# A change to a kernel

A Trainium2 kernel in raw Bass. Each change is traced through the code before it is run; then its result is given, and at the end why.

## The inputs

From the reference program:

~~~python
D_MODEL = 1024
BATCH = 1
SEQ = 512
DEPTH = 1
DEC_BATCH = 8
DEC_SEQ = 4
PAST_LEN = 2048
PAGE_SIZE = 128
EPS = 1e-6
N_MEM = 256
POOL_WINDOWS = (2, 4, 8, 16)
POOL_GROUP = 128
POOL_WIDTH = POOL_GROUP * len(POOL_WINDOWS)
POOL_HIST = max(POOL_WINDOWS) - 1
MLA_HEADS = 8
Q_LORA = 384
KV_LORA = 256
QK_NOPE = 64
QK_ROPE = 32
V_HEAD = 64
ROPE_BASE = 10000.0
ATTN_BLOCK = 128
X_HEADS = 4
X_HEAD_DIM = 128
X_WIDTH = X_HEADS * X_HEAD_DIM
N_BRANCH = 3
SPLITS = (POOL_WIDTH, Q_LORA, KV_LORA, QK_ROPE, X_WIDTH)
IN_WIDTH = sum(SPLITS) + N_BRANCH * D_MODEL
PEER_HEADS = 8
N_KEYS = 128
N_EXPERTS = N_KEYS * N_KEYS
PEER_QDIM = 256
PEER_HALF = PEER_QDIM // 2
PEER_TOPK = 16
PEER_CHUNK = 128
kernel_name = 'pool_mla_memory_peer_hybrid_step'
~~~

The reference program's inputs, by name, type and shape:

~~~text
x_prompt: float32 [1, 512, 1024]
x_sample: float32 [8, 4, 1024]
cache_kv_latent: float32 [1, 160, 128, 256]
cache_k_rope: float32 [1, 160, 128, 32]
state_pool: float32 [1, 8, 15, 512]
cache_mem_k: float32 [1, 8, 256, 4, 128]
cache_mem_v: float32 [1, 8, 256, 4, 128]
page_table: int32 [8, 16]
mem_prompt: float32 [1, 256, 1024]
attn_norm: float32 [1, 1024]
w_in: float32 [1, 1024, 4768]
q_norm: float32 [1, 384]
kv_norm: float32 [1, 256]
w_q_up: float32 [1, 384, 8, 96]
w_uk: float32 [1, 256, 8, 64]
w_uv: float32 [1, 256, 8, 64]
w_pool_grp: float32 [1, 4, 128, 128]
pool_scale: float32 [1, 512]
mem_norm: float32 [1, 1024]
w_mem_k: float32 [1, 1024, 4, 128]
w_mem_v: float32 [1, 1024, 4, 128]
w_pool_out: float32 [1, 512, 1024]
w_mla_out: float32 [1, 512, 1024]
w_x_out: float32 [1, 512, 1024]
w_o: float32 [1, 1024, 1024]
ffn_norm: float32 [1, 1024]
w_peer_q: float32 [1, 1024, 8, 256]
peer_k1: float32 [1, 128, 128]
peer_k2: float32 [1, 128, 128]
peer_u: float32 [1, 16384, 1024]
peer_v: float32 [1, 16384, 1024]
final_norm: float32 [1024]
~~~

## The kernel

This version passes the check below. Parts that the changes do not touch are left out, as marked.

~~~python
from contextlib import ExitStack
from itertools import chain as joined
import concourse.bass as bass
from concourse import mybir
from concourse.bass import DynSlice, IndirectOffsetOnAxis
ALU = mybir.AluOpType
ACT = mybir.ActivationFunctionType
F32 = mybir.dt.float32
U32 = mybir.dt.uint32
AX_X = mybir.AxisListType.X
P = 128
D = 1024
DK = D // P
EPS = 1e-6
NS = 32
NB = 8
TS = 4
SEQ = 512
NT = NS + SEQ
# ... lines 20 to 25 left out
H = 8
NOPE, ROPE, VD = 64, 32, 64
QD = NOPE + ROPE
QL, KL = 384, 256
XH, XD = 4, 128
PAGES, PAGE = 16, 128
PGRP = 2
LATW = KL + ROPE
OFF_U, OFF_CQ, OFF_CKV, OFF_KR, OFF_QX, OFF_G = 0, 512, 896, 1152, 1184, 1696
EH, NKEY, TOPK = 8, 128, 16
RING = 12
QUADS = P // 4
QJ = 2 * EH
# ... lines 39 to 48 left out
STREAM = [("qkv", 0, 256), ("qkv", 256, 256), ("qkv", 512, 160),
          ("u", 0, 256), ("u", 256, 256), ("qx", 0, 256), ("qx", 256, 256),
          ("mk", 0, 256), ("mk", 256, 256), ("mv", 0, 256), ("mv", 256, 256)]
WRING = 4
# ... lines 53 to 57 left out
        elif what in ("u", "qx"):
# ... lines 59 to 74 left out
    return out + [("v", TILES - 1, n) for n in range(NS)]
ORDER = gather_order()
# ... lines 77 to 104 stand in the diff
    def advance(self, tick):
        while self.done < len(TICKS) and TICKS[self.done] <= tick:
            next(self.units)
            self.done += 1
# ... lines 109 to 116 left out
    for n, (kind, q, h, _) in enumerate(ATT):
# ... lines 118 to 123 left out
def hybrid_step(nc, x_prompt, x_sample, cache_lat, cache_kr, state_pool, cache_mk, cache_mv, page_table,
# ... lines 125 to 128 left out
    with ExitStack() as ctx:
        sem = lambda name: ctx.enter_context(nc.semaphore(name))
        ARENA = 207 * 1024
        arena = ctx.enter_context(nc.sbuf_tensor("arena", [P, ARENA // 4], F32))
        bank = ctx.enter_context(nc.psum_tensor("bank", [P, 8, 512], F32))
        def at(kb, shape, dt=F32):
            n = 1
            for s in shape:
                n *= s
            a = int(kb * 256)
            assert a == kb * 256 and a + n <= ARENA // 4, (kb, shape)
            v = arena[:, a:a + n]
            if dt != F32:
                v = v.bitcast(dt)
            if len(shape) > 1:
                names = "abcd"[:len(shape)]
                v = v.rearrange(f"p ({' '.join(names)}) -> p {' '.join(names)}",
                                **{n: s for n, s in zip(names, shape)})
            return v
# ... lines 148 to 160 left out
        pagetab = at(4.25, [P], mybir.dt.int32)
# ... lines 162 to 169 left out
        xnT = at(20, [DK, NT])
        pyT = at(37, [4, NT])
        moT = at(45.5, [4, NT])
        xoT = at(54, [4, NT])
        qxT = at(62.5, [4, NT])
        qT = at(71, [H, NT])
        cT = at(88, [2, NT])
        krT = at(92.25, [NT])
        cqkv = at(94.5, [TILES, 672])
# ... lines 179 to 191 left out
        qnT = at(164.75, [3, NT])
        qtm = at(147.75, [2, 768])
        dT = at(155.75, [PG, NT])
        wpool = at(171.5, [PG, P])
        psum_a = at(164.75, [SEQ + HIST])
        psum_b = at(167, [SEQ + HIST])
        ssum_a = at(169.25, [NB, HIST + TS])
        ssum_b = at(170, [NB, HIST + TS])
        wukT = at(45.5, [H, KL])
        qlat = at(6, [2, NB, H, TS])
# ... lines 202 to 221 stand in the diff
        rmax, nm, alpha, psm = (at(104.65625 + 0.0625 * i, [STEPS]) for i in range(4))
        rnew, nmn, psn, lsum, lrec = (at(104.90625 + 0.0078125 * i, [2]) for i in range(5))
# ... lines 224 to 229 left out
        kT = at(115.75, [H, SEQ])
        vtm = at(131.75, [4, 512])
        mkT = at(139.75, [XH, MEM])
# ... lines 233 to 241 stand in the diff
        hall_a, hall_b = at(62.5, [2, D]), at(37, [3, D])
        hall = [hall_a[:, 0], hall_a[:, 1], hall_b[:, 0], hall_b[:, 1], hall_b[:, 2]]
        hn_a, hn_b = at(70.5, [2, D]), at(57, [D])
        hn = [hn_a[:, 0], hn_a[:, 1], hn_b, hn_a[:, 0], hn_a[:, 1]]
        hnT = xnT
        sc_a, sc_b = at(78.5, [2, QJ, NKEY]), at(49, [QJ, NKEY])
# ... lines 248 to 279 left out
        ld_const, ld_gain, ld_w, ld_state = sem("ld_const"), sem("ld_gain"), sem("ld_w"), sem("ld_state")
        zeroed = sem("zeroed")
        ld_x = [sem(f"ld_x{i}") for i in range(3)]
        sqrt_done, xs_done, xT_mm, xT_ev = map(sem, ("sqrt_done", "xs_done", "xT_mm", "xT_ev"))
        ld_ring = [sem(f"ld_ring{i}") for i in range(WRING)]
        st_mm, st_ev = sem("st_mm"), sem("st_ev")
        rstd_read, q_sqrt, q_norm_done, kr_done, c_mm, c_ev_d, c_ev_a = map(
            sem, ("rstd_read", "q_sqrt", "q_norm_done", "kr_done", "c_mm", "c_ev_d", "c_ev_a"))
# ... lines 288 to 301 stand in the diff
            sem, ("mt_mm", "mt_ev", "ms_mm", "ms_max", "ms_exp", "mp_mm", "mp_ev", "mo_mm", "mo_ev",
                  "mx_mm", "mx_ev"))
        bank_zero = sem("bank_zero")
# ... lines 305 to 317 stand in the diff
         acc_free, hs_zero, ld_hs) = map(sem, (
            "tk_gap", "tk_exp", "id_next", "idt_mm", "idt_ev", "gelu_done", "w_done", "wt_mm", "z_zero", "z_done",
            "u_free", "v_free", "acc_free", "hs_zero", "ld_hs"))
        f_sqrt, f_out = sem("f_sqrt"), sem("f_out")
        h_in = sem("h_in")
        st_y = sem("st_y")
        stored, st_lat, st_pool = sem("stored"), sem("st_lat"), sem("st_pool")
        dve_chain, act_chain = sem("dve_chain"), sem("act_chain")
        block = ctx.enter_context(nc.Block())
        @block.sync
        def _(sp):
            n_store = 0
            def store(dst, src):
                nonlocal n_store
                n_store += 1
                sp.dma_start(dst, src).then_inc(stored, 16)
            def load_x(i):
                if i >= 3:
                    sp.wait_ge(xT_mm, 2 * (i - 2))
                dst = xin[:, i % 3]
                if i == 0:
                    sp.dma_start(dst[0:NS], x_sample.rearrange("b t d -> (b t) d")).then_inc(ld_x[0], 16)
# ... lines 340 to 378 left out
            sp.dma_start(pagetab[0:1], page_table.rearrange("(a b) n -> a (b n)", a=1)).then_inc(ld_gain, 16)
            sp.dma_start(hist[0:NB * HIST], state_pool[0].rearrange("b t c -> (b t) c")).then_inc(ld_state, 16)
# ... lines 381 to 391 left out
            for dst, src in ((lat_s[0].rearrange("b t c -> (b t) c"), cqkv[0:NS, 0, QL:QL + KL]),
                             (lat_p[0, 0].rearrange("(t p) c -> p t c", p=P), cqkv[:, 1:, QL:QL + KL]),
                             (kr_s[0].rearrange("b t c -> (b t) c"), krp[0:NS, 0, NOPE:QD]),
                             (kr_p[0, 0].rearrange("(t p) c -> p t c", p=P), krp[:, 1:, NOPE:QD])):
                sp.dma_start(dst, src).then_inc(st_lat, 16)
            sp.wait_ge(qu_mm, 2 * TILES)
            sp.dma_start(wpool[:], w_pool_grp[0].rearrange("g c d -> c g d")).then_inc(ld_pool, 16)
            sp.wait_ge(uo_ev, 2)
            for b in range(NB):
                sp.dma_start(pool_s[0, b, HIST - TS:HIST], uout[b * TS:(b + 1) * TS, 0]).then_inc(st_pool, 16)
# ... lines 402 to 487 stand in the diff
                    sp.wait_ge(ps_mm, STEPS)
# ... lines 489 to 504 stand in the diff
            sp.wait_ge(wo_ev, 20)
            for j in range(4):
# ... lines 507 to 515 left out
            sp.wait_ge(st_pool, 16 * (NB + 1))
# ... lines 517 to 519 left out
        def _(pool):
            pool.memset(ss[:], 1.0).then_inc(zeroed, 1)
            pool.memset(cqkv[:, 0], 0.0).then_inc(zeroed, 1)
            pool.memset(krp[:], 0.0).then_inc(zeroed, 1)
            pool.memset(uP[:, :, 0:HIST], 0.0).then_inc(zeroed, 1)
            pool.memset(eps[:], EPS).then_inc(zeroed, 1)
# ... lines 526 to 552 stand in the diff
                if s >= RING:
# ... lines 554 to 568 left out
        def _(pe):
            def turn(dst, src, n):
                return pe.transpose(dst, src, eye[0:n, 0:n])
            def sum_k(dst, lhs, rhs, n):
                for k in range(n):
                    last = pe.matmul(dst, lhs(k), rhs(k), start=(k == 0), stop=(k == n - 1))
                return last
# ... lines 576 to 709 left out
            def att_scores(u):
# ... lines 711 to 713 left out
                dst = bank[:, u % 3, 0:L]
# ... lines 715 to 718 left out
            def att_turn(u):
                L = ATT[u][3]
# ... lines 721 to 748 left out
            for u in range(len(ATT) + 5):
# ... lines 750 to 755 left out
                for g, (_, _, _, end) in enumerate(GROUPS):
                    if u - 5 == end:
# ... lines 758 to 792 stand in the diff
                                     start=False, stop=True)
                if g == HALVES - 1:
                    for c in range(2):
                        for j in range(4):
                            pe.matmul(bank[32 * j:32 * j + 32, 6, w:w + NS],
                                      qlat[:, c, 4 * a + j].rearrange("p h t -> p (h t)"), cnew[:, c],
# ... lines 799 to 830 stand in the diff
                for c in range(2):
                    last = turn(bank[:, 7, c * P:(c + 1) * P], olat[:, c * P:(c + 1) * P], P)
                last.then_inc(po_mm, 1)
# ... lines 834 to 851 left out
            def mem_out(b):
# ... lines 853 to 855 left out
                turn(bank[:, 7, 384:512], smo[:, b % 2], P).then_inc(mx_mm, 1)
# ... lines 857 to 865 left out
            def mem_values(b):
# ... lines 867 to 869 left out
                for m in range(2):
                    for h in range(XH):
                        last = pe.matmul(bank[32 * h:32 * h + TS, 7, 256:256 + XD], smpT[:, m, 32 * h:32 * h + TS],
                                         smem[b % 3][:, 1, m, h * XD:(h + 1) * XD], start=(m == 0), stop=(m == 1))
                last.then_inc(mo_mm, 1)
            def sample():
                pe.wait_ge(pq_ev, QJ)
                pe.wait_ge(sc_ev, QJ)
                page_turns(0)
# ... lines 879 to 899 stand in the diff
                                         wuvs[:, c, h * VD:(h + 1) * VD], start=(c == 0), stop=(c == 1))
# ... lines 901 to 903 left out
                for c in range(4):
                    last = turn(bank[:, 7, c * NS:(c + 1) * NS], osmp[0:NS, c * P:(c + 1) * P], NS)
# ... lines 906 to 922 left out
                pe.wait_ge(mx_ev, NB)
            def part(g):
                c0, w, tiles = PARTS[g]
                mine = slice(c0, c0 + w)
                if g == 1:
                    pe.wait_ge(pq_ev, QJ)
# ... lines 929 to 941 stand in the diff
                for q in range(4):
                    pe.wait_ge(ld_wo[q % 3], 16 * wo_loads(g, q))
                    for t, p in enumerate(tiles):
# ... lines 945 to 947 left out
                        sum_k(bank[0:n, 4 + r % 4, 0:256], lambda k: mgT[:, k, t * P:t * P + n],
                              lambda k: wo[:, q % 3, k], DK).then_inc(wo_mm, 1)
# ... lines 950 to 964 left out
                if g == 0:
                    pe.wait_ge(ld_keys, 32)
                    for a in range(2):
                        last = turn(bank[:, 7, a * P:(a + 1) * P], keys[:, a], P)
# ... lines 969 to 978 stand in the diff
                        pe.wait_ge(pq_ev, QJ * g + i + 1)
                        if i >= 2:
                            pe.wait_ge(sc_ev, QJ * g + i - 1)
                        if g == 0 and i == 0:
                            pe.wait_ge(key_ev, 1)
                        for t, p in enumerate(tiles):
# ... lines 985 to 989 left out
            def turn_ids(p):
# ... lines 991 to 993 left out
                turn(bank[:, 0, 0:P], idF[:, p % 2], P).then_inc(idt_mm, 1)
            def turn_weights(p):
# ... lines 996 to 998 left out
                turn(bank[:, 1, 0:P], wts[:], P).then_inc(wt_mm, 1)
# ... lines 1000 to 1028 left out
        def _(act):
# ... lines 1030 to 1035 left out
            def copy(dst, src, scale=1.0):
                return act.activation(dst, src, ACT.Copy, scale=scale)
# ... lines 1038 to 1112 left out
            for n in range(4):
                act.wait_ge(uk_mm, n + 1)
                copy(wukT[0:NOPE, 2 * n:2 * n + 2].rearrange("p a b -> p (a b)"), bank[0:NOPE, n]).then_inc(uk_ev, 1)
            act.wait_ge(ql_mm, 1)
            for c in range(2):
                src = bank[:, 4].rearrange("p (h c b t) -> p c b h t", h=H, c=2, b=NB)[:, c]
                copy(qlat[:, c], src).then_inc(ql_ev, 1)
# ... lines 1120 to 1123 left out
            def prompt_kv_out(n):
                act.wait_ge(kv_mm, n + 1)
                b = n % 4
                if n < H:
                    dst, r = kT[0:NOPE, n], NOPE
                elif n < H + 4:
                    dst, r = vtm[:, n - H], P
                else:
                    m = n - H - 4
                    dst, r = mkT[:, 2 * m:2 * m + 2].rearrange("p a b -> p (a b)"), P
# ... lines 1134 to 1140 stand in the diff
            for u in range(len(ATT) + 6):
                if u < len(ATT):
# ... lines 1143 to 1149 left out
                if 2 <= u <= len(ATT) + 1:
                    L = ATT[u - 2][3]
# ... lines 1152 to 1154 left out
                    copy(prbT[:, u % 2, 0:L // P].rearrange("p a b -> p (a b)"),
                         bank[:, 3 + u % 2, 0:L]).then_inc(at_te, 1)
                for g, (kind, q, _, end) in enumerate(GROUPS):
                    if u - 5 == end:
                        act.wait_ge(at_xm, g + 1)
# ... lines 1160 to 1174 stand in the diff
                    if n >= 1:
                        act.wait_ge(ms_mm, n)
                    copy(smT[:, 2 * i:2 * i + 2].rearrange("p a b -> p (a b)"), bank[:, 4 + i]).then_inc(mt_ev, 1)
            def sample():
                act.wait_ge(id_next, 2)
# ... lines 1180 to 1200 stand in the diff
                        if g == HALVES - 1:
                            act.activation(probn[:, a], bank[:, 6, w:w + NS], ACT.Exp, scale=MLA_SCALE,
                                           bias=nm[:, s:s + 1], accum_out=psn[:, a:a + 1])
                        act.activation(prob[:, s % 2], bank[:, 6, 0:w], ACT.Exp, scale=MLA_SCALE, bias=nm[:, s:s + 1],
                                       accum_out=psm[:, s:s + 1]).then_inc(ps_exp, 1)
# ... lines 1206 to 1209 left out
                copy(moT[:, :, SEQ:NT], bank[:, 7, 0:4 * NS].rearrange("p (c n) -> p c n", c=4)).then_inc(sot_ev, 1)
                yield
                mem_out(0)
                for n in range(NB + 2):
                    if 1 <= n <= NB:
                        act.wait_ge(mp_mm, n)
                        if n >= 2:
                            act.wait_ge(mo_mm, n - 1)
                        copy(smpT.rearrange("p m r -> p (m r)"), bank[:, 7, 0:2 * P]).then_inc(mp_ev, 1)
# ... lines 1219 to 1233 left out
            def part(g):
                c0, w, tiles = PARTS[g]
                for n in range(MERGE):
                    done = MERGE * g + n
# ... lines 1238 to 1300 left out
            def spread(p):
# ... lines 1302 to 1307 left out
                dst = zw.rearrange("p (j i) c -> p j (i c)", j=4)[:, :, 0:33 * w - 32:33]
# ... lines 1309 to 1342 left out
        def _(dve):
# ... lines 1344 to 1357 left out
            def out_x(i):
                r = NS if i == 0 else P
                for c in range(2):
# ... lines 1361 to 1364 left out
                    dst = xnT[:, 4 * c:4 * c + 4, cols(i)] if i < TILES else \
# ... lines 1366 to 1384 left out
            def rope(dst, src, cos, sin, ta, tb):
# ... lines 1386 to 1400 left out
            for t in range(TILES):
                r = rows(t)
                dve.wait_ge(qu_ev, 2 * (t + 1))
                q = qtm[0:r, t % 2].rearrange("p (h e) -> p h e", h=H)[:, :, NOPE:QD]
                cs = [trig[0:r, t, 16 * k:16 * k + 16].unsqueeze(1).to_broadcast([r, H, 16]) for k in range(2)]
                dve.wait_ge(*((qu_rope, t) if t else (kr_done, 1)))
                rope(q, q, cs[0], cs[1], rot_a[0:r], rot_b[0:r]).then_inc(qu_rope, 1)
            for k, r in enumerate((NS, HIST)):
                dve.wait_ge(uo_mm, k + 1)
                dve.tensor_copy(uout[0:r, k], bank[0:r, 1 + k]).then_inc(uo_ev, 1)
            dve.wait_ge(qt_ev, 2 * TILES)
            for j in range(4):
                mine = slice(32 * j, 32 * j + 32)
                for a in range(2):
                    b = 4 * a + j
                    dve.tensor_copy(qrot[mine, a], qT[NOPE:QD, :, SEQ + b * TS:SEQ + (b + 1) * TS])
            dve.wait_ge(c_ev_a, TILES)
            for j in range(4):
                last = dve.tensor_copy(krn[32 * j:32 * j + 32], krT[NOPE:QD, SEQ:NT])
            last.then_inc(ql_ev, 1)
            dve.wait_ge(hi_ev, 1)
            dve.wait_ge(st_mm, len(UNITS))
            dve.wait_ge(qu_mm, 2 * TILES)
            for g in range(PG):
                n, w = HIST + SEQ, 2 << g
# ... lines 1426 to 1480 left out
            def gather_values(s):
                a, g = s // HALVES, s % HALVES
                dve.wait_ge(pv_mm, s + 1)
                dve.wait_ge(ps_exp, s + 1)
                part = bank[:, 7, 256:512]
                one = slice(s, s + 1)
                if g == 0:
                    if a >= 1:
                        dve.wait_ge(ol_done, a)
                    dve.tensor_copy(lsum[:, a:a + 1], psm[:, one])
                    link(dve.tensor_copy(acc[:], part))
                    dve.sem_inc(pv_ev, 1)
# ... lines 1493 to 1495 left out
                dve.sem_inc(pv_ev, 1)
                if g == HALVES - 1:
                    link(tt(lsum[:, a:a + 1], lsum[:, a:a + 1], psn[:, a:a + 1], ALU.add))
                    link(dve.reciprocal(lrec[:, a:a + 1], lsum[:, a:a + 1]))
                    if a >= 1:
                        dve.wait_ge(po_mm, a)
                    ts(olat[:], acc[:], lrec[:, a:a + 1], None, ALU.mult).then_inc(ol_done, 1)
            def values_out(a):
                dve.wait_ge(po_mm, a + 1)
                for c in range(2):
# ... lines 1506 to 1521 stand in the diff
                dve.wait_ge(so_mm, 1)
                dve.tensor_copy(osmp[0:NS], bank[0:NS, 6]).then_inc(so_ev, 1)
# ... lines 1524 to 1528 left out
                for n in range(NB + 2):
# ... lines 1530 to 1534 left out
                    if 1 <= n <= NB:
# ... lines 1536 to 1538 left out
                        dve.wait_ge(mo_mm, b + 1)
                        if b >= 2:
                            dve.wait_ge(mx_mm, b - 1)
                        ts(smo[:, b % 2], bank[:, 7, 256:256 + XD], mrec[:, b:b + 1], None, ALU.mult).then_inc(mo_ev, 1)
                    yield
# ... lines 1544 to 1550 stand in the diff
                    if g == 1 and n == 0:
                        dve.wait_ge(wo_mm, 8)
# ... lines 1553 to 1558 left out
                    dve.wait_ge(mg_ev, done + 1)
                    yield
                dve.wait_ge(ld_hall, 16 if g == 0 else 48)
                for q in range(4):
                    for t, p in enumerate(tiles):
                        r, n = 8 * g + q * len(tiles) + t, rows((p + 1) % TILES)
                        dve.wait_ge(wo_mm, r + 1)
                        mine = hall[p][0:n, 256 * q:256 * q + 256]
                        tt(mine, mine, bank[0:n, 4 + r % 4, 0:256], ALU.add).then_inc(wo_ev, 1)
# ... lines 1568 to 1594 left out
            def pick(n):
# ... lines 1596 to 1619 left out
                for side, pos, dst in ((0, selaf, e1), (1, selbf, e2)):
                    step(tt(onehot[:], pos.rearrange("p a b -> p (a b)").unsqueeze(2).to_broadcast([P, 32, 16]),
                            iota16.unsqueeze(1).to_broadcast([P, 32, 16]), ALU.is_equal))
                    for h in range(2):
                        mine = onehot[:, 16 * h:16 * h + 16]
# ... lines 1625 to 1629 left out
                mine = slice(32 * q, 32 * q + 32)
# ... lines 1631 to 1655 left out
            def weights(p):
# ... lines 1657 to 1660 left out
                mine = tt(wts[:, 0:w], act_g[:, 0:w], gates[:, p % 2, 0:w], ALU.mult)
# ... lines 1662 to 1720 left out
def shape_constants():
# ... lines 1722 to 1728 left out
    smask = np.full((NS, NB, NS), -1.0e30, f)
# ... lines 1730 to 1757 left out
    for i, shape in enumerate(_OUTS):
# ... lines 1759 to 1762 left out
~~~

## The check

Each version is built for the chip and then run in the instruction-level simulator with its race detector on. The run must end, and the outputs must be finite and agree with the reference within bounds. A version can fail by a data race, a semaphore race, a deadlock, NaN or inf, wrong values, a read of memory that it has not written, or a refusal by the build. The simulator fills memory that was never written with NaN and refuses most reads of bytes that still belong to an earlier tile.

## Change 1, to the kernel above

~~~diff
--- before.py
+++ after.py
@@ -77,28 +77,29 @@
 PLACE = {entry: s for s, entry in enumerate(ORDER)}
 PARTS = ((0, 256, (0, 1)), (256, 288, (2, 3, 4)))
 MERGE = 3 * DK
+MPAIRS = MERGE // 2
 LAG = 4
 HALVES = PAGES // PGRP
 STEPS = 2 * HALVES
-def own_pages(s):
-    mine = [(j, k) for j in range(4) for k in range(PGRP)]
-    return (mine, []) if s < 2 else (mine[0:6], mine[6:])
+ROWS = P // NS
 def background_ticks():
     u0, u1 = PLACE["u", 0, 0], PLACE["u", 1, 0]
-    ticks = [u0 + 3 + 2 * i for i in range(3 * (STEPS + 1))]
-    ticks += [u0 + 106 + 2 * i for i in range(3)]
-    ticks += [u0 + 113 + 9 * i // 4 for i in range(2 * (NB + 2))]
-    ticks += [u0 + 160 + 23 * h // 10 for h in range(2 * MERGE)]
-    ticks += [u1 + 17 + 2 * r for r in range(12)]
-    ticks += [u1 + 43 + 2 * t for t in range(3)]
-    ticks += [u1 + 50 + 5 * t // 2 for t in range(3)]
-    ticks += [u1 + 58 + 14 * j // 5 for j in range(QJ + 2)]
+    ticks = [u0 + 3 + 25 * i // 12 for i in range(3 * (STEPS + 1))]
+    ticks += [u0 + 109 + 2 * i for i in range(3)]
+    ticks += [u0 + 116 + 9 * i // 4 for i in range(2 * (NB + 2))]
+    ticks += [u0 + 162 + 11 * h // 4 for h in range(2 * MERGE)]
+    ticks += [u1 + 38 + 11 * r // 4 for r in range(12)]
+    ticks += [u1 + 73 + 2 * t for t in range(3)]
+    ticks += [u1 + 80 + 5 * t // 2 for t in range(3)]
+    ticks += [u1 + 88 + 4 * j for j in range(QJ + 2)]
     return ticks
 TICKS = background_ticks()
 def wo_loads(g, q):
     return 2 * g + q // 3 + 1 if q % 3 == 0 else g + 1
-def pq_loads(g, j):
-    return (3 if j % 6 < 4 else 2) * g + j // 6 + 1
+def pq_loads(g, jj):
+    return (3 if jj % 3 < 2 else 2) * g + jj // 3 + 1
+def merge_unit(n):
+    return n // 2, n % 2, 2 * (n // 6) + n % 2, n // 2 % 3
 class Background:
     def __init__(self, units):
         self.units, self.done = units, 0
@@ -202,20 +203,20 @@
         qrot = at(8, [2, H, TS])
         krn = at(8.25, [NS])
         cnew = at(8.375, [2, NS])
-        cnewt = at(8.625, [KL])
-        smask = at(9.625, [2, NS])
+        cnewt = at(118, [KL])
+        smask = at(8.625, [2, NS])
         qxs = at(19.25, [XH, NS])
-        paged = [119, 163, 172]
-        lat = [at(a, [4, PGRP, KL]) for a in paged]
-        rop = [at(a + 8, [PGRP, P]) for a in paged]
-        latT = at(105, [4, 2, PGRP * P])
+        paged = [119, 127, 163, 171]
+        lat = [at(a, [PGRP, ROWS, KL]) for a in paged]
+        rop = [at(179 + i, [PGRP, ROWS, ROPE]) for i in range(4)]
+        latT = at(105, [2, PGRP, ROWS, P])
         ropT = at(113, [PGRP * P])
-        prob = at(128, [2, PGRP * P])
-        probT = at(130, [PGRP, P])
-        newT = at(131, [P])
-        probn = at(131.5, [2, NS])
-        acc = at(132, [KL])
-        olat = at(133, [KL])
+        prob = at(183, [2, PGRP * P])
+        probT = at(185, [PGRP * ROWS, NS])
+        probn = at(186, [2, NS])
+        newT = at(186.25, [NS])
+        acc = at(117, [KL])
+        olat = at(116, [KL])
         olatT = at(114, [2, H, NB, TS])
         osmp = at(116, [512])
         wuvs = at(105, [2, 512])
@@ -233,9 +234,9 @@
         prb = at(144, [3, 512])
         prbT = at(150, [2, 4, P])
         otm = at(154, [2, 512])
-        wmg = at(163, [4, 12, P])
+        wmg = at(163, [2, 12, 2 * P])
         wo = at(163, [3, DK, 256])
-        wpq = at(163, [6, DK, P])
+        wpq = at(163, [3, DK, 2 * P])
         mgT = at(105, [DK, 288])
         sig = at(114, [2, 288])
         qp = at(116.25, [2, 288])
@@ -288,14 +289,13 @@
         qu_mm, qu_ev, qu_rope, qt_mm, qt_ev = map(sem, ("qu_mm", "qu_ev", "qu_rope", "qt_mm", "qt_ev"))
         hi_mm, hi_ev, uo_mm, uo_ev, pool_d, pool_mm, pool_ev = map(
             sem, ("hi_mm", "hi_ev", "uo_mm", "uo_ev", "pool_d", "pool_mm", "pool_ev"))
-        ld_pool = sem("ld_pool")
+        ld_pool, rp_ev = sem("ld_pool"), sem("rp_ev")
         uk_mm, uk_ev, ql_mm, ql_ev = map(sem, ("uk_mm", "uk_ev", "ql_mm", "ql_ev"))
-        ld_page = [sem(f"ld_page{i}") for i in range(3)]
-        ld_pagp = [sem(f"ld_pagp{i}") for i in range(3)]
+        ld_page = [sem(f"ld_page{i}") for i in range(4)]
         ld_smem = [sem(f"ld_smem{i}") for i in range(3)]
         ld_wuv = sem("ld_wuv")
-        pt_mm, pt_ev, ps_mm, ps_max, ps_exp, pp_mm, pp_ev, pv_mm, pv_ev, ol_done, po_mm, po_ev = map(
-            sem, ("pt_mm", "pt_ev", "ps_mm", "ps_max", "ps_exp", "pp_mm", "pp_ev",
+        pt_mm, pt_ev, ps_mm, ps_max, ps_exp, pp_ev, pv_mm, pv_ev, ol_done, po_mm, po_ev = map(
+            sem, ("pt_mm", "pt_ev", "ps_mm", "ps_max", "ps_exp", "pp_ev",
                   "pv_mm", "pv_ev", "ol_done", "po_mm", "po_ev"))
         so_mm, so_ev, sot_mm, sot_ev = map(sem, ("so_mm", "so_ev", "sot_mm", "sot_ev"))
         (mt_mm, mt_ev, ms_mm, ms_max, ms_exp, mp_mm, mp_ev, mo_mm, mo_ev, mx_mm, mx_ev) = map(
@@ -305,13 +305,13 @@
         kv_mm, kv_ev, krk_done = sem("kv_mm"), sem("kv_ev"), sem("krk_done")
         (at_mm, at_max, at_exp, at_tm, at_te, at_pv, at_oe, at_xm, at_xe) = map(
             sem, ("at_mm", "at_max", "at_exp", "at_tm", "at_te", "at_pv", "at_oe", "at_xm", "at_xe"))
-        ld_mg, mg0 = ld_ring, [16 * len(range(i, len(STREAM), WRING)) for i in range(4)]
+        ld_mg, mg0 = ld_ring, [16 * len(range(i, len(STREAM), WRING)) for i in range(2)]
         mg_gate, mg_mm, mg_sig, mg_ev = sem("mg_gate"), sem("mg_mm"), sem("mg_sig"), sem("mg_ev")
         ld_wo = [sem(f"ld_wo{i}") for i in range(3)]
         ld_hall, wo_mm, wo_ev = sem("ld_hall"), sem("wo_mm"), sem("wo_ev")
         hn_rep, h_sqrt, h_norm, hT_mm, hT_ev = map(sem, ("hn_rep", "h_sqrt", "h_norm", "hT_mm", "hT_ev"))
         ld_keys, key_mm, key_ev = sem("ld_keys"), sem("key_mm"), sem("key_ev")
-        ld_pq = [sem(f"ld_pq{i}") for i in range(6)]
+        ld_pq = [sem(f"ld_pq{i}") for i in range(3)]
         pq_mm, pq_ev, sc_mm, sc_ev = map(sem, ("pq_mm", "pq_ev", "sc_mm", "sc_ev"))
         land = [sem(f"land{i}") for i in range(RING)]
         (tk_gap, tk_exp, id_next, idt_mm, idt_ev, gelu_done, w_done, wt_mm, z_zero, z_done, u_free, v_free,
@@ -402,86 +402,89 @@
             sp.dma_start(pool_p[0, 0], uout[0:HIST, 1]).then_inc(st_pool, 16)
             sp.wait_ge(qt_mm, 2 * TILES)
             def load_pages(s):
-                i, a, g = s % 3, s // HALVES, s % HALVES
-                if s >= 3:
-                    sp.wait_ge(pv_mm, s - 2)
-                elif s >= 1:
+                i, a, g = s % 4, s // HALVES, s % HALVES
+                if s >= 4:
+                    sp.wait_ge(pv_mm, s - 3)
+                elif s == 0:
                     sp.wait_ge(pq_mm, QJ)
                 for j in range(4):
                     n = (4 * a + j) * PAGES + g * PGRP
-                    ks = [k for jj, k in own_pages(s)[0] if jj == j]
-                    if not ks:
-                        continue
+                    mine = slice(NS * j, NS * j + NS)
                     _, pages = nc.values_load_multi_w_load_instructions(
-                        pagetab[0:1, n:n + len(ks)], engines=[mybir.EngineType.SP], min_val=0,
+                        pagetab[0:1, n:n + PGRP], engines=[mybir.EngineType.SP], min_val=0,
                         max_val=cache_lat.shape[1] - 1)
-                    for k, page in zip(ks, pages):
-                        sp.dma_start(lat[i][:, j, k],
-                                     cache_lat[0][DynSlice(page, 1)].rearrange("a p c -> (a p) c")).then_inc(
+                    for k, page in enumerate(pages):
+                        sp.dma_start(lat[i][mine, k].rearrange("p i c -> p (i c)"),
+                                     cache_lat[0][DynSlice(page, 1)].rearrange("a (p i) c -> (a p) (i c)", i=ROWS)).then_inc(
                             ld_page[i], 16)
-                        sp.dma_start(rop[i][:, k, ROPE * j:ROPE * (j + 1)],
-                                     cache_kr[0][DynSlice(page, 1)].rearrange("a p c -> (a p) c")).then_inc(
+                        sp.dma_start(rop[i][mine, k].rearrange("p i c -> p (i c)"),
+                                     cache_kr[0][DynSlice(page, 1)].rearrange("a (p i) c -> (a p) (i c)", i=ROWS)).then_inc(
                             ld_page[i], 16)
             def load_memory(b):
                 if b < 3:
-                    sp.wait_ge(pv_mm, (STEPS - 2, STEPS - 1, STEPS - 1)[b])
+                    sp.wait_ge(pv_mm, (STEPS - 1, STEPS, STEPS)[b])
                 else:
                     sp.wait_ge(mo_mm, b - 2)
                     sp.wait_ge(mt_mm, 2 * (b - 2))
                 for k, src in enumerate((cache_mk, cache_mv)):
                     sp.dma_start(smem[b % 3][:, k], src[0, b].rearrange("(m p) h e -> p m (h e)", p=P)).then_inc(
                         ld_smem[b % 3], 16)
-            def load_merge(g, n):
-                f, i = n // 3, n % 3
-                if n >= 4:
-                    sp.wait_ge(mg_mm, MERGE * g + n - 3)
+            def load_merge(g, m):
+                f2, i = m // 3, m % 3
+                if m >= 2:
+                    sp.wait_ge(mg_mm, MERGE * g + 2 * m - 2)
                 elif g == 0:
                     sp.wait_ge(pool_mm, 2 * PG)
                     sp.wait_ge(pool_d, PG)
                 else:
-                    sp.wait_ge(mo_mm, (NB - 1, NB, NB, NB - 2)[n])
+                    sp.wait_ge(mo_mm, NB)
                     sp.wait_ge(mt_mm, 2 * NB)
-                c = OFF_G + i * D + f * P
+                c = OFF_G + i * D + 2 * f2 * P
                 wout = (w_pool_out, w_mla_out, w_x_out)[i]
-                sp.dma_start(wmg[:, n % 4, 0:8], w_in[0][:, c:c + P].rearrange("(k p) n -> p k n", p=P)).then_inc(
-                    ld_mg[n % 4], 16)
-                sp.dma_start(wmg[:, n % 4, 8:12],
-                             wout[0][:, f * P:(f + 1) * P].rearrange("(k p) n -> p k n", p=P)).then_inc(
-                    ld_mg[n % 4], 16)
+                sp.dma_start(wmg[:, m % 2, 0:8], w_in[0][:, c:c + 2 * P].rearrange("(k p) n -> p k n", p=P)).then_inc(
+                    ld_mg[m % 2], 16)
+                sp.dma_start(wmg[:, m % 2, 8:12],
+                             wout[0][:, 2 * f2 * P:2 * (f2 + 1) * P].rearrange("(k p) n -> p k n", p=P)).then_inc(
+                    ld_mg[m % 2], 16)
             def load_wo(g, q):
                 if q < 3:
-                    sp.wait_ge(mg_mm, MERGE * g + 22 + q)
+                    sp.wait_ge(mg_mm, MERGE * g + (22, 24, 24)[q])
                 else:
                     sp.wait_ge(wo_mm, 8 * g + len(PARTS[g][2]))
                 sp.dma_start(wo[:, q % 3], w_o[0][:, 256 * q:256 * q + 256].rearrange("(k p) n -> p k n", p=P)).then_inc(
                     ld_wo[q % 3], 16)
-            wq = w_peer_q[0].rearrange("(k p) h (a c) -> p k (h a) c", p=P, a=2)
-            def load_queries(g, j):
-                if j < 6:
-                    sp.wait_ge(wo_mm, 8 * g + (j // 2 + 2) * len(PARTS[g][2]))
-                else:
-                    sp.wait_ge(pq_mm, QJ * g + j - 5)
-                sp.dma_start(wpq[:, (j + 2) % 6], wq[:, :, j]).then_inc(ld_pq[j % 6], 16)
-            for n in range(4):
-                load_merge(0, n)
+            wq = w_peer_q[0].rearrange("(k p) h c -> p k h c", p=P)
+            def load_queries(g, jj):
+                if jj < 3:
+                    sp.wait_ge(wo_mm, 8 * g + (jj + 2) * len(PARTS[g][2]))
+                else:
+                    sp.wait_ge(pq_mm, QJ * g + 2 * jj - 4)
+                sp.dma_start(wpq[:, (jj + 1) % 3], wq[:, :, jj]).then_inc(ld_pq[jj % 3], 16)
+            for m in range(2):
+                load_merge(0, m)
             sp.wait_ge(at_mm, len(ATT))
             sp.wait_ge(at_pv, len(ATT))
             sp.wait_ge(at_xm, len(GROUPS))
             sp.wait_ge(st_lat, 16 * 4)
             sp.wait_ge(st_pool, 16 * (NB + 1))
-            load_merge(0, 4)
+            load_merge(0, 2)
             sp.dma_start(hall_a[:], x_prompt[0, 0:2 * P].rearrange("(t p) d -> p t d", p=P)).then_inc(ld_hall, 16)
             sp.dma_start(keys[:, 0], peer_k1[0]).then_inc(ld_keys, 16)
             sp.dma_start(keys[:, 1], peer_k2[0]).then_inc(ld_keys, 16)
-            for n in range(5, MERGE):
-                load_merge(0, n)
+            for m in range(3, MPAIRS):
+                load_merge(0, m)
             for q in range(4):
                 load_wo(0, q)
-            for j in range(QJ):
-                load_queries(0, j)
+            for jj in range(EH):
+                load_queries(0, jj)
             sp.wait_ge(ld_gain, 16 * 13)
             for s in range(STEPS):
                 load_pages(s)
+                if s == 2:
+                    sp.wait_ge(sc_ev, QJ)
+                    for j in range(4):
+                        sp.dma_start(cnewt[NS * j:NS * j + NS],
+                                     lat_s[0].rearrange("b t c -> (b t) c")).then_inc(ld_wuv, 16)
             for b in range(NB):
                 load_memory(b)
                 if b == 2:
@@ -489,16 +492,16 @@
                     sp.dma_start(wuvs[:], w_uv[0].rearrange("(k p) h e -> p k (h e)", p=P)).then_inc(ld_wuv, 16)
             sp.wait_ge(pv_mm, STEPS)
             sp.dma_start(gfin[:], final_norm.rearrange("(a d) -> a d", a=1).to_broadcast([P, D])).then_inc(ld_gain, 16)
-            for n in range(MERGE):
-                load_merge(1, n)
+            for m in range(MPAIRS):
+                load_merge(1, m)
             for q in range(3):
                 load_wo(1, q)
             sp.wait_ge(mg_mm, 2 * MERGE)
             sp.dma_start(hall_b[:, 0:2], x_prompt[0, 2 * P:4 * P].rearrange("(t p) d -> p t d", p=P)).then_inc(ld_hall, 16)
             sp.dma_start(hall_b[0:NS, 2], x_sample.rearrange("b t d -> (b t) d")).then_inc(ld_hall, 16)
             load_wo(1, 3)
-            for j in range(QJ):
-                load_queries(1, j)
+            for jj in range(EH):
+                load_queries(1, jj)
             sp.wait_ge(f_out, 1)
             sp.dma_start(y_p[0, 0:P], hall[0]).then_inc(st_y, 16)
             sp.wait_ge(hs_zero, 1)
@@ -526,27 +529,9 @@
             def gather(s, table, ix):
                 pool.indirect_dma_start(out=ring[s % RING], out_offset=None, in_=table[0],
                                         in_offset=IndirectOffsetOnAxis(ap=ix, axis=0)).then_inc(land[s % RING], 16)
-            def load_pages(s):
-                i, a, g = s % 3, s // HALVES, s % HALVES
-                if s >= 3:
-                    pool.wait_ge(pv_mm, s - 2)
-                n = (4 * a + 3) * PAGES + g * PGRP
-                _, pages = nc.values_load_multi_w_load_instructions(
-                    pagetab[0:1, n:n + PGRP], engines=[mybir.EngineType.Pool], min_val=0, max_val=cache_lat.shape[1] - 1)
-                for (j, k), page in zip(own_pages(s)[1], pages):
-                    pool.dma_start(lat[i][:, j, k],
-                                   cache_lat[0][DynSlice(page, 1)].rearrange("a p c -> (a p) c")).then_inc(
-                        ld_pagp[i], 16)
-                    pool.dma_start(rop[i][:, k, ROPE * j:ROPE * (j + 1)],
-                                   cache_kr[0][DynSlice(page, 1)].rearrange("a p c -> (a p) c")).then_inc(
-                        ld_pagp[i], 16)
             for s, (kind, p, n) in enumerate(ORDER):
                 if s == 0:
                     pool.wait_ge(stored, 16 * 3)
-                    pool.wait_ge(pq_mm, QJ)
-                    pool.wait_ge(ld_gain, 16 * 13)
-                if (s - 9) % 6 == 0 and 2 <= (s - 9) // 6 < STEPS:
-                    load_pages((s - 9) // 6)
                 if s == 130:
                     pool.wait_ge(po_mm, 2)
                     pool.memset(zw[:], 0.0).then_inc(z_zero, 1)
@@ -758,35 +743,27 @@
                         att_out(g)
             pe.wait_ge(at_xe, len(GROUPS))
             def page_turns(s):
-                i = s % 3
-                for queue, which in ((0, ld_page), (1, ld_pagp)):
-                    count = sum(len(own_pages(t)[queue]) for t in range(i, s + 1, 3))
-                    if count:
-                        pe.wait_ge(which[i], 32 * count)
-                for u in range(5):
-                    n = 5 * s + u
+                i = s % 4
+                pe.wait_ge(ld_page[i], 16 * 16 * (s // 4 + 1))
+                for u in range(4):
+                    n, c, page = 4 * s + u, u // PGRP, u % PGRP
                     if n >= 2:
                         pe.wait_ge(pt_ev, n - 1)
-                    for k in range(2 * PGRP if u < 4 else PGRP):
-                        if u < 4:
-                            c, page = k // PGRP, k % PGRP
-                            src = lat[i][:, u, page, c * P:(c + 1) * P]
-                        else:
-                            src = rop[i][:, k]
-                        last = turn(bank[:, 4 + n % 2, k * P:(k + 1) * P], src, P)
+                    for r in range(ROWS):
+                        last = turn(bank[:, 4 + n % 2, r * P:(r + 1) * P], lat[i][:, page, r, c * P:(c + 1) * P], P)
                     last.then_inc(pt_mm, 1)
             def page_scores(s):
                 a, g = s // HALVES, s % HALVES
-                pe.wait_ge(pt_ev, 5 * (s + 1))
+                pe.wait_ge(pt_ev, 4 * (s + 1))
+                pe.wait_ge(rp_ev, s + 1)
                 if s >= 1:
                     pe.wait_ge(ps_exp, s)
-                if s == HALVES:
-                    pe.wait_ge(pp_ev, s)
                 w = PGRP * P
                 for c in range(2):
                     for j in range(4):
                         pe.matmul(bank[32 * j:32 * j + 32, 6, 0:w], qlat[:, c, 4 * a + j].rearrange("p h t -> p (h t)"),
-                                  latT[:, j, c], start=(c == 0), stop=False)
+                                  latT[:, c, :, :, 32 * j:32 * j + 32].rearrange("p k r q -> p (k r) q"),
+                                  start=(c == 0), stop=False)
                 for j in range(4):
                     rope = slice(32 * j, 32 * j + 32)
                     last = pe.matmul(bank[rope, 6, 0:w], qrot[rope, a].rearrange("p h t -> p (h t)"), ropT[rope],
@@ -799,32 +776,29 @@
                                       start=(c == 0), stop=False)
                     for j in range(4):
                         rope = slice(32 * j, 32 * j + 32)
-                        last = pe.matmul(bank[rope, 6, w:w + NS], qrot[rope, a].rearrange("p h t -> p (h t)"), krn[rope],
-                                         start=False, stop=True)
+                        last = pe.matmul(bank[rope, 6, w:w + NS], qrot[rope, a].rearrange("p h t -> p (h t)"),
+                                         krn[rope], start=False, stop=True)
                 last.then_inc(ps_mm, 1)
-            def page_probs(s):
-                a, g = s // HALVES, s % HALVES
-                pe.wait_ge(ps_exp, s + 1)
+            def page_values(s):
+                i, a, g = s % 4, s // HALVES, s % HALVES
+                pe.wait_ge(pp_ev, s + 1)
                 if s >= 1:
                     pe.wait_ge(pv_ev, s)
                 if s == HALVES:
                     pe.wait_ge(po_ev, 1)
+                if g == HALVES - 1:
+                    pe.wait_ge(ld_wuv, 64)
                 for k in range(PGRP):
-                    last = turn(bank[:, 7, k * P:(k + 1) * P], prob[:, s % 2, k * P:(k + 1) * P], P)
-                if g == HALVES - 1:
-                    last = turn(bank[0:NS, 6, 3 * P:4 * P], probn[:, a], P)
-                last.then_inc(pp_mm, 1)
-            def page_values(s):
-                i, a, g = s % 3, s // HALVES, s % HALVES
-                pe.wait_ge(pp_ev, s + 1)
-                for k in range(PGRP):
-                    for j in range(4):
-                        last = pe.matmul(bank[32 * j:32 * j + 32, 7, 256:512], probT[:, k, 32 * j:32 * j + 32],
-                                         lat[i][:, j, k], start=(k == 0), stop=(k == PGRP - 1 and g < HALVES - 1))
+                    for r in range(ROWS):
+                        for j in range(4):
+                            mine = slice(32 * j, 32 * j + 32)
+                            last = pe.matmul(bank[mine, 7, 256:512], probT[mine, k * ROWS + r], lat[i][mine, k, r],
+                                             start=(k == 0 and r == 0),
+                                             stop=(k == PGRP - 1 and r == ROWS - 1 and g < HALVES - 1))
                 if g == HALVES - 1:
                     for j in range(4):
-                        last = pe.matmul(bank[32 * j:32 * j + 32, 7, 256:512], newT[0:NS, 32 * j:32 * j + 32],
-                                         cnewt[0:NS], start=False, stop=True)
+                        mine = slice(32 * j, 32 * j + 32)
+                        last = pe.matmul(bank[mine, 7, 256:512], newT[mine], cnewt[mine], start=False, stop=True)
                 last.then_inc(pv_mm, 1)
             def page_out(a):
                 pe.wait_ge(ol_done, a + 1)
@@ -879,21 +853,19 @@
                 for s in range(STEPS + 1):
                     if s == HALVES + 1:
                         page_out(0)
-                    if s >= 1:
-                        page_probs(s - 1)
                     if s < STEPS:
                         page_scores(s)
                     yield
+                    if s >= 1:
+                        page_values(s - 1)
+                    yield
                     if s + 1 < STEPS:
                         page_turns(s + 1)
-                    yield
-                    if s >= 1:
-                        page_values(s - 1)
                     yield
                 page_out(1)
                 yield
                 pe.wait_ge(po_ev, 2)
-                pe.wait_ge(ld_wuv, 16)
+                pe.wait_ge(ld_wuv, 80)
                 for h in range(H):
                     for c in range(2):
                         last = pe.matmul(bank[0:NS, 6, h * VD:(h + 1) * VD], olatT[:, c, h].rearrange("p b t -> p (b t)"),
@@ -929,13 +901,15 @@
                     pe.wait_ge(sc_ev, QJ)
                 for n in range(MERGE):
                     done, b = MERGE * g + n, 4 + 2 * (n % 2)
-                    src = (pyT, moT, xoT)[n % 3]
-                    pe.wait_ge(ld_mg[n % 4], mg0[n % 4] + 32 * (MERGE // 4 * g + n // 4 + 1))
+                    m, side, f, i = merge_unit(n)
+                    src, cut = (pyT, moT, xoT)[i], slice(side * P, side * P + P)
+                    if side == 0:
+                        pe.wait_ge(ld_mg[m % 2], mg0[m % 2] + 32 * (MPAIRS // 2 * g + m // 2 + 1))
                     if done >= 2:
                         pe.wait_ge(mg_ev, done - 1)
-                    sum_k(bank[:, b, 0:w], lambda k: wmg[:, n % 4, k], lambda k: xnT[:, k, mine], DK).then_inc(mg_gate, 1)
-                    yield
-                    sum_k(bank[:, b + 1, 0:w], lambda k: wmg[:, n % 4, 8 + k], lambda k: src[:, k, mine],
+                    sum_k(bank[:, b, 0:w], lambda k: wmg[:, m % 2, k, cut], lambda k: xnT[:, k, mine], DK).then_inc(mg_gate, 1)
+                    yield
+                    sum_k(bank[:, b + 1, 0:w], lambda k: wmg[:, m % 2, 8 + k, cut], lambda k: src[:, k, mine],
                           4).then_inc(mg_mm, 1)
                     yield
                 pe.wait_ge(mg_ev, MERGE * (g + 1))
@@ -969,10 +943,11 @@
                     last.then_inc(key_mm, 1)
                 for j in range(QJ + 2):
                     if j < QJ:
-                        pe.wait_ge(ld_pq[j % 6], 16 * pq_loads(g, j))
+                        jj, cut = j // 2, slice(j % 2 * P, j % 2 * P + P)
+                        pe.wait_ge(ld_pq[jj % 3], 16 * pq_loads(g, jj))
                         if j >= 2:
                             pe.wait_ge(pq_ev, QJ * g + j - 1)
-                        sum_k(bank[:, 4 + j % 2, 0:w], lambda k: wpq[:, (j + 2) % 6, k], lambda k: hnT[:, k, mine],
+                        sum_k(bank[:, 4 + j % 2, 0:w], lambda k: wpq[:, (jj + 1) % 3, k, cut], lambda k: hnT[:, k, mine],
                               DK).then_inc(pq_mm, 1)
                     if j >= 2:
                         i = j - 2
@@ -1134,7 +1109,6 @@
                 copy(dst, bank[0:r, b]).then_inc(kv_ev, 1)
             act.wait_ge(uo_mm, 2)
             copy(cnew[:], cT[:, :, SEQ:NT])
-            copy(cnewt[0:NS], cqkv[0:NS, 0, QL:QL + KL])
             copy(qxs[:], qxT[:, :, SEQ:NT])
             for n in range(KV_UNITS):
                 prompt_kv_out(n)
@@ -1160,15 +1134,11 @@
                         dst = moT if kind == "mla" else xoT
                         copy(dst[:, :, cols(q + 1)], bank[:, 7].rearrange("p (c n) -> p c n", c=4)).then_inc(at_xe, 1)
             def turns_out(s):
-                for u in range(5):
-                    act.wait_ge(pt_mm, 5 * s + u + 1)
+                for u in range(4):
+                    act.wait_ge(pt_mm, 4 * s + u + 1)
                     if s >= 1:
                         act.wait_ge(ps_mm, s)
-                    src = bank[:, 4 + (5 * s + u) % 2]
-                    if u < 4:
-                        copy(latT[:, u].rearrange("p a b -> p (a b)"), src).then_inc(pt_ev, 1)
-                    else:
-                        copy(ropT[:], src[:, 0:PGRP * P]).then_inc(pt_ev, 1)
+                    copy(latT[:, u // PGRP, u % PGRP].rearrange("p a b -> p (a b)"), bank[:, 4 + u % 2]).then_inc(pt_ev, 1)
             def mem_out(n):
                 for i in range(2):
                     act.wait_ge(mt_mm, 2 * n + i + 1)
@@ -1180,21 +1150,14 @@
                 turns_out(0)
                 for s in range(STEPS + 1):
                     a, g = s // HALVES, s % HALVES
-                    if s >= 1:
-                        act.wait_ge(pp_mm, s)
-                        if s >= 2:
-                            act.wait_ge(pv_mm, s - 1)
-                        if (s - 1) % HALVES == HALVES - 1:
-                            copy(newT[0:NS], bank[0:NS, 6, 3 * P:4 * P])
-                        copy(probT.rearrange("p a b -> p (a b)"), bank[:, 7, 0:PGRP * P]).then_inc(pp_ev, 1)
+                    yield
                     yield
                     if s + 1 < STEPS:
                         turns_out(s + 1)
-                    yield
                     if s < STEPS:
                         act.wait_ge(ps_max, s + 1)
                         if s >= 2:
-                            act.wait_ge(pp_mm, s - 1)
+                            act.wait_ge(pp_ev, s - 1)
                         if g >= 1:
                             act.activation(alpha[:, s:s + 1], nm[:, s - 1:s], ACT.Exp, scale=-1.0, bias=nm[:, s:s + 1])
                         w = PGRP * P
@@ -1506,16 +1469,34 @@
                     last = dve.tensor_copy(olatT[:, c, :, 4 * a:4 * a + 4], bank[:, 7, c * P:(c + 1) * P].rearrange(
                         "p (j h t) -> p h j t", j=4, h=H))
                 last.then_inc(po_ev, 1)
+            def turn_probs(s):
+                a, g = s // HALVES, s % HALVES
+                dve.wait_ge(ps_exp, s + 1)
+                if s >= 1:
+                    dve.wait_ge(pv_mm, s)
+                if g == HALVES - 1:
+                    dve.transpose(newT[:], probn[:, a])
+                dve.transpose(probT.rearrange("p a b -> p (a b)"), prob[:, s % 2]).then_inc(pp_ev, 1)
+            def turn_rope(s):
+                dve.wait_ge(ld_page[s % 4], 16 * 16 * (s // 4 + 1))
+                if s >= 1:
+                    dve.wait_ge(ps_mm, s)
+                dve.transpose(ropT[:], rop[s % 4].rearrange("p k r c -> p (k r c)")).then_inc(rp_ev, 1)
             def sample():
+                turn_rope(0)
                 for s in range(STEPS + 1):
                     if s == HALVES + 1:
                         values_out(0)
+                    if s >= 1:
+                        turn_probs(s - 1)
                     yield
                     if s < STEPS:
                         largest(s)
                     yield
                     if s >= 1:
                         gather_values(s - 1)
+                    if s + 1 < STEPS:
+                        turn_rope(s + 1)
                     yield
                 values_out(1)
                 yield
@@ -1544,7 +1525,7 @@
             def part(g):
                 c0, w, tiles = PARTS[g]
                 for n in range(MERGE):
-                    done, f, i = MERGE * g + n, n // 3, n % 3
+                    done, (_, _, f, i) = MERGE * g + n, merge_unit(n)
                     yield
                     dve.wait_ge(mg_sig, done + 1)
                     dve.wait_ge(mg_mm, done + 1)
~~~

### Trace

1. Hunks in order.
 - Constants: `MPAIRS`=12 and `ROWS`=4 are new, `own_pages` goes, ticks move, `merge_unit` is added.
 - Arena: four 8 KB `lat` slots, four 1 KB `rop` slots; `prob`, `probT`, `probn`, `newT`, `acc`, `olat`, `cnewt`, `smask` move; `wmg`, `wpq` are regrouped.
 - Semaphores: `rp_ev` added, `ld_pagp` and `pp_mm` removed, `ld_page` has 4, `ld_pq` 3.
 - SP: page, merge, wo and query loads, plus a `cnewt` load from `lat_s`.
 - Pool: page loads and two start waits removed.
 - PE: page turns, scores, values (banks 4 to 7), merge, queries.
 - ACT: `cnewt` copy and probability copies removed.
 - DVE: `turn_probs`, `turn_rope`, merge indices.

2. Arena. `lat` is 2·4·256·4 = 8 KB: 119-127, 127-135, 163-171, 171-179. `rop` fills 179-183, `prob` 183-185, `probT` 185-186, `probn` 186-186.25, `newT` ends at 186.375. `latT` is 105-113, `ropT` 113-114, `olatT` 114-116, `olat` 116-117, `acc` 117-118, `cnewt` 118-119. No overlap among simultaneously live sample buffers. `osmp` 116-118 covers `olat` and `acc`, but DVE writes it after `so_mm`, which PE reaches only after `po_ev` 2.

3. Are old contents dead? `wpq` spans 163-187, and `load_pages(0)` waits `sp.wait_ge(pq_mm, QJ)`; slots 1 to 3 follow in SP order, after all query matmuls have completed. `mgT` (105-114) was read by wo matmuls, earlier on PE, whose matmuls complete in order. `qp` (116.25-118.5) overlaps `cnewt`; `sp.wait_ge(sc_ev, QJ)` precedes that DMA. `acc` and `olat` are written only after `pv_mm`, behind PE's own `sc_ev` wait. Bytes 134-135 and the ring's place are in omitted lines, as are early uses of 8.625 where `smask` now sits.

4. Page DMA. Each `load_pages(s)` issues 4·2·2 = 16 DMAs, 256 increments; both readers wait `16 * 16 * (s // 4 + 1)`: 256 at s=0, 512 at s=4, 1024 at s=15. Could a later load fill an earlier count? Load s=4 waits `pv_mm` 1, after `page_turns(0)` and, through `rp_ev` 1, after `turn_rope(0)`. The full count is exact. The source `a (p i) c -> (a p) (i c)` has a=1 and row stride 1024 elements, so 32 partitions receive contiguous 4 KB. Token 4p+r lands at partition 32j+p, row r.

5. Scores layout. Turn u: c=u//2, page=u%2, four transposes fill one bank of 512 columns; ACT copies to `latT[:, c, page]` with the same u. Bank 4+n%2 equals 4+u%2 because 4s is even. The scores read `latT[:, c, :, :, 32j:32j+32]` as 8·32 = 256 columns in order (k,r,q), strides 512 and 128, so k and r merge. The output has 256 columns. The moving operand has two free dimensions, while the output has one; the element counts agree, and the access pattern fits the operand form.

6. `ropT`. VectorE transposes independent 32×32 blocks, as the Trainium skill states on its VectorE page. So block (j,k,r) of `rop` becomes `ropT[32j+c, (k r) 32 + p]`: the same column order as step 5. Does `turn_rope(s)` overwrite a live tile? It waits `ps_mm` s, when scores s-1 are finished. PE then waits `rp_ev` s+1.

7. Probabilities. `turn_probs` gives `probT[32j+q, kr, row]`; PE contracts 32 tokens against `lat[i][mine, k, r]`. Token and quadrant match. Operands start at 32j and outputs at 32j: tile (32j,32j). The Trainium skill's PSUM page forbids unordered writes from different row tiles of one tiling mode into one bank × quadrant; here every quadrant has one row tile. `start` on k=0,r=0 clears bank 7 for that quadrant only, and each j has its own.

8. Last half, s=7 and 15: `newT` block j is keys × rows, `cnewt` holds all 32 tokens in each quadrant. Its four DMAs give `ld_wuv` 64; `wuvs` follows `load_memory(2)`, hence `pv_mm` 16, so it cannot help satisfy 64; the later wait is 80. `lat_s` was stored before, closed by `sp.wait_ge(st_lat, 16 * 4)`.

9. Removed waits. ACT's reuse of `prob[s%2]` waits `pp_ev` s-1, the transpose of s-2. `probT` is rewritten after `pv_mm` s. Bank 7 values wait `pv_ev` s, and at s=8 `po_ev` 1. Bank 6 no longer receives the transposed new block, so the dropped `pp_ev` wait guards nothing; `ps_exp` remains. Pool's `pq_mm` wait protected page slots it no longer writes; its waits on indices are omitted.

10. Deadlock, s=0: DVE `turn_rope(0)`, PE turns and ACT `turns_out(0)` feed scores 0. Middle iteration s=5: scores 5 need `pt_ev` 24 and `rp_ev` 6, both from iteration 4's third unit. Values 4 need `pp_ev` 5, from DVE's first unit; `turn_probs(4)` needs `ps_exp` 5 from iteration 4. Turns 6 use load 6, needing `pv_mm` 3, already done. At s=16 only values 15 and its gather remain. ACT still has three yields if omitted line 1206 or so keeps its own. No cycle here.

11. Memory phase. By the old merge waits, `smem` is consistent with 163, 171 and 179. Slot 0 replaces `lat[2]`, last used at s=14: `pv_mm` 15. Slots 1 and 2 need s=15: `pv_mm` 16. The waits `(STEPS - 1, STEPS, STEPS)` agree.

12. Merge. n=0..5 gives f,i = (0,0),(1,0),(0,1),(1,1),(0,2),(1,2); n=22,23 gives f=6,7 and i=2. Loads use f2=m//3, i=m%3, and `cut` selects f. `mg_mm` 2m-2 frees slot m-2: m=2 needs 2, m=11 needs 20. `mg0` is 48 for both, each load adds 32, with six loads per slot and part. DVE takes f,i from `merge_unit`; ACT's use of n is omitted.

13. wo slots are 163, 171, 179; `wmg` slots are 163-175 and 175-187. Waits 22, 24, 24 fit. `wpq` slot (jj+1)%3 takes wo slots 1, 2, 0 after q=1, 2, 3, which is `(jj + 2)` passes. For jj=3, `pq_mm` 2; jj=7, 10. `ld_pq` counts per part are 3, 3, 2, as `pq_loads` returns.

14. Ticks keep 51+3+20+48+12+3+3+18 units. The first group ends at u0+107, `page_out(1)` follows at u0+109, before Pool's `s == 130` wait on `po_mm` 2. The final tick moves from u1+105 to u1+156; the foreground picks that use those scores are partly omitted, leaving a possible schedule deadlock untested.

15. Weighing: no fault is established. The riskiest new access is the quadrant-local `probT[mine, ...]` against `lat[i][mine, k, r]`, closed by the identical (k,r,q) order and `pe.wait_ge(pp_ev, s + 1)`. Remaining doubt is the later ticks, `smask`'s new place and 134-135. The forecast is a pass.

Verdict before the run: it passes the check (chance of passing: 79 in 100).

### Result

The version passed the check. It also gave the right result on a Trainium2 chip.

## Why change 1 passed

A near version failed with a data race:

~~~text
PsumBankConflict: PSUM bank conflict (core 0): PE WRITE(bank) and the earlier PE WRITE(bank) both use PSUM bank 6, partitions 0-31, and nothing orders them: the earlier instruction is PE instruction #1413 and engine PE is only synchronized with PE instructions through #1404. PSUM collision: two Tensor Engine matmuls from different row tiles (stationary operands at SBUF partitions 0 and 32, tiling mode 32x32) write the same PSUM bank quadrant (partitions 0-31 and 0-31) without ordering. The PE array runs different row tiles of one tiling mode concurrently; on trn2 this is NRT error 1004 (PSUM_COLLISION) at 4 or more fp32 columns per matmul and silently wrong sums at 1-2 columns.
[cut]
~~~

From that version to this one (the hunks that bear on the fault; 4 others are left out):

~~~diff
--- before.py
+++ after.py
@@ -201,9 +201,9 @@
         wukT = at(45.5, [H, KL])
         qlat = at(6, [2, NB, H, TS])
-        qrot = at(8, [NB, H, TS])
-        krn = at(9, [NS])
-        cnew = at(9.125, [2, NS])
+        qrot = at(8, [2, H, TS])
+        krn = at(8.25, [NS])
+        cnew = at(8.375, [2, NS])
         cnewt = at(118, [KL])
-        smask = at(9.375, [2, NS])
+        smask = at(8.625, [2, NS])
         qxs = at(19.25, [XH, NS])
         paged = [119, 127, 163, 171]
@@ -746,20 +746,15 @@
                 i = s % 4
                 pe.wait_ge(ld_page[i], 16 * 16 * (s // 4 + 1))
-                for u in range(5):
-                    n = 5 * s + u
+                for u in range(4):
+                    n, c, page = 4 * s + u, u // PGRP, u % PGRP
                     if n >= 2:
                         pe.wait_ge(pt_ev, n - 1)
-                    if u < 4:
-                        c, page = u // PGRP, u % PGRP
-                        for r in range(ROWS):
-                            last = turn(bank[:, 4 + n % 2, r * P:(r + 1) * P], lat[i][:, page, r, c * P:(c + 1) * P], P)
-                    else:
-                        for k in range(PGRP):
-                            last = turn(bank[:, 4 + n % 2, k * P:(k + 1) * P],
-                                        rop[i][:, k].rearrange("p r c -> p (r c)"), P)
+                    for r in range(ROWS):
+                        last = turn(bank[:, 4 + n % 2, r * P:(r + 1) * P], lat[i][:, page, r, c * P:(c + 1) * P], P)
                     last.then_inc(pt_mm, 1)
             def page_scores(s):
                 a, g = s // HALVES, s % HALVES
-                pe.wait_ge(pt_ev, 5 * (s + 1))
+                pe.wait_ge(pt_ev, 4 * (s + 1))
+                pe.wait_ge(rp_ev, s + 1)
                 if s >= 1:
                     pe.wait_ge(ps_exp, s)
@@ -770,10 +765,8 @@
                                   latT[:, c, :, :, 32 * j:32 * j + 32].rearrange("p k r q -> p (k r) q"),
                                   start=(c == 0), stop=False)
-                for r in range(ROWS):
-                    for j in range(4):
-                        turned = slice(32 * r, 32 * r + 32)
-                        dst = bank[32 * j:32 * j + 32, 6, 0:w].rearrange("p (k r q) -> p k r q", k=PGRP, r=ROWS)[:, :, r]
-                        last = pe.matmul(dst, qrot[turned, 4 * a + j].rearrange("p h t -> p (h t)"),
-                                         ropT[turned, :, 32 * j:32 * j + 32], start=False, stop=(r == ROWS - 1))
+                for j in range(4):
+                    rope = slice(32 * j, 32 * j + 32)
+                    last = pe.matmul(bank[rope, 6, 0:w], qrot[rope, a].rearrange("p h t -> p (h t)"), ropT[rope],
+                                     start=False, stop=True)
                 if g == HALVES - 1:
                     for c in range(2):
@@ -784,5 +777,5 @@
                     for j in range(4):
                         rope = slice(32 * j, 32 * j + 32)
-                        last = pe.matmul(bank[rope, 6, w:w + NS], qrot[rope, 4 * a + j].rearrange("p h t -> p (h t)"),
+                        last = pe.matmul(bank[rope, 6, w:w + NS], qrot[rope, a].rearrange("p h t -> p (h t)"),
                                          krn[rope], start=False, stop=True)
                 last.then_inc(ps_mm, 1)
@@ -1386,5 +1375,7 @@
             for j in range(4):
                 mine = slice(32 * j, 32 * j + 32)
-                dve.tensor_copy(qrot[mine], qT[NOPE:QD, :, SEQ:NT].rearrange("p h (b t) -> p b h t", t=TS))
+                for a in range(2):
+                    b = 4 * a + j
+                    dve.tensor_copy(qrot[mine, a], qT[NOPE:QD, :, SEQ + b * TS:SEQ + (b + 1) * TS])
             dve.wait_ge(c_ev_a, TILES)
             for j in range(4):
@@ -1487,5 +1478,11 @@
                     dve.transpose(newT[:], probn[:, a])
                 dve.transpose(probT.rearrange("p a b -> p (a b)"), prob[:, s % 2]).then_inc(pp_ev, 1)
+            def turn_rope(s):
+                dve.wait_ge(ld_page[s % 4], 16 * 16 * (s // 4 + 1))
+                if s >= 1:
+                    dve.wait_ge(ps_mm, s)
+                dve.transpose(ropT[:], rop[s % 4].rearrange("p k r c -> p (k r c)")).then_inc(rp_ev, 1)
             def sample():
+                turn_rope(0)
                 for s in range(STEPS + 1):
                     if s == HALVES + 1:
~~~

The easiest place to break is the rope term of `page_scores`, which adds into bank 6. With four rows per partition, one whole 128×128 transpose puts each row r's rope features at partitions 32r, for all four sequences.

The near version did that: `for r in range(ROWS)` took `qrot[turned, 4 * a + j]` at partitions 32r and wrote quadrant j. Four row tiles therefore wrote each quadrant with no wait between them. The message shows it: stationary operands at SBUF partitions 0 and 32, mode 32x32, bank 6, partitions 0-31. The pair is likely r=0 and r=1 at j=0, since the later instruction is not printed.

The passing version turns rope on VectorE: `dve.transpose(ropT[:], ...)` works on 32×32 blocks, so sequence j's features stay at partitions 32j. One matmul per j, `bank[rope, 6, 0:w], qrot[rope, a]...ropT[rope]`, uses row tile 32j for quadrant j. The new-key matmul with `krn[rope]` uses the same tile.

The deciding rule comes from the message and the PSUM page: matmuls from different row tiles of one tiling mode may not write one bank × quadrant unordered, which is where the collision was measured. Four row tiles in four different quadrants of bank 6 passed here, although the page also quotes a wider rule for the whole bank. Queue order does not protect here. The chip run was right for this version; no chip run of the near version is shown.

The trace in hindsight. Steps 5 and 6 establish the column order and the 32×32 turn. Step 7 cites the deciding rule but applies it only to bank 7's value matmuls; the bank 6 rope matmuls, where the near version failed, are never tested for row tiles.

Step 10 is false in "At s=16 only values 15 and its gather remain": `turn_probs(s - 1)` also runs there, as `turn_probs(15)`.

The other numbers recount correctly. Step 14's "before Pool's `s == 130` wait" rests on a left-out `gather_order`, and step 11's `smem` places are inferred. Step 10 also leans on an unseen yield. The pass settles the later ticks, `smask`'s new place and bytes 134-135 for the simulator; the right chip result agrees.

To carry over. When a layout change moves a small-K matmul's operands to other partitions, list for each PSUM bank and quadrant the start partitions of every stationary operand that writes it without a wait that covers the earlier matmul, or an explicit drain, between; 32-row tiles of one tiling mode must not differ there.
